# A change to a kernel

A Trainium2 kernel in raw Bass. Each change is traced through the code before it is run; then its result is given, and at the end why.

## The inputs

From the reference program:

~~~python
D_MODEL = 1024
BATCH = 1
SEQ = 256
DEPTH = 2
GRID_W = 64
CTX_LEN = 256
N_MIXERS = 4
Q_BLOCK = 128
ROPE_BASE = 10000.0
EPS = 1e-6
ADA_CHUNKS = 6
RET_HEADS = 4
RET_DK = D_MODEL // RET_HEADS
RET_DV = 2 * RET_DK
RET_CHUNK = 128
DIFF_HEADS = 8
DIFF_DH = D_MODEL // (2 * DIFF_HEADS)
DIFF_DV = 2 * DIFF_DH
NA_HEADS = 16
NA_DH = D_MODEL // NA_HEADS
NA_WIN_H = 8
NA_WIN_W = 16
MLA_HEADS = 16
MLA_Q_RANK = 256
MLA_KV_RANK = 128
MLA_NOPE = 64
MLA_ROPE = 32
MLA_V = 64
MLA_QK = MLA_NOPE + MLA_ROPE
FFN_HIDDEN = -(-8 * D_MODEL // (3 * 256)) * 256
CHUNK = 64
D_FF = 4096
LN_EPS = 1e-5
NORM_EPS = 1e-6
H_A = 4
DK_A = 128
DV_A = 128
CONV_K = 4
A_QK = H_A * DK_A
A_V = H_A * DV_A
H_B = 4
D_B = 128
B_PREV = 8
REL_CLIP = 128
B_W = H_B * D_B
H_C = 8
HKV_C = 2
G_C = H_C // HKV_C
D_C = 64
WINDOW = 128
C_PREV = WINDOW // CHUNK
C_Q = H_C * D_C
C_KV = HKV_C * D_C
N_BRANCH = 3
IN_SPLITS = (A_QK, A_QK, A_V, H_A, H_A, A_V, B_W, B_W, B_W, C_Q, C_KV, C_KV)
D_IN = sum(IN_SPLITS)
def setup_inputs(seed=0):
    out = dict(first_inputs(seed))
    for name, value in second_inputs(seed + 1).items():
        if name != "x":
            out[name + "_2"] = value
    return out
def setup_inputs(seed=0):
    import zlib
    import numpy as np
    out = dict(_drawn_inputs(seed))
    spreads = {}
    factors = {'ret_norm_g': 8.0,
     'diff_q_norm_g': 8.0,
     'diff_k_norm_g': 8.0,
     'diff_lambda': 8.0,
     'diff_subln_g': 25.116,
     'b_in_2': 8.0,
     'a_log_2': 4.779,
     'gdn_norm_g_2': 44.279,
     'rel_bias_2': 29.55,
     'sinks_2': 30.62,
     'b_gate_2': 8.0}
    for name, (base, spread) in spreads.items():
        noise = np.random.default_rng([zlib.crc32(name.encode()), seed]).standard_normal(out[name].shape)
        drawn = base * np.exp(spread * noise) if base else spread * noise
        out[name] = jnp.asarray(drawn.astype(out[name].dtype))
    for name, factor in factors.items():
        out[name] = (out[name] * factor).astype(out[name].dtype)
    return out
~~~

## The kernel

This version passes the check below. Parts that the changes do not touch are left out, as marked.

~~~python
import math
from contextlib import ExitStack
import numpy as np
import concourse.bass as bass
from concourse import mybir
F32 = mybir.dt.float32
F32R = mybir.dt.float32r
ALU = mybir.AluOpType
ACT = mybir.ActivationFunctionType
AX = mybir.AxisListType.X
P = 128
D = 1024
DC = D // P
T = 256
TT = 2 * T
CTX, LAT = slice(0, T), slice(T, TT)
EPS = 1e-6
LN_EPS = 1e-5
RET_H, RET_VB = 4, 4
FFN_B = 22
FF_B = 32
LAMBDA_INIT = 0.8 - 0.6 * math.exp(-0.3)
ALPHA = 4.0 ** 0.25
LAYERS2 = 2
# ... lines 25 to 30 stand in the diff
         ("w_out", 4, 4), ("ff2_in", 32, 32), ("ff2_out", 16, 4)]
N1 = sum(t for _, t, _ in FIRST)
G1 = sum(g for _, _, g in FIRST)
NL = sum(t for _, t, _ in LAYER)
GL = sum(g for _, _, g in LAYER)
NORMS = 4 + 3 * LAYERS2
TILES = N1 + LAYERS2 * NL + SPLIT
assert NL % 4 == 0 and GL % 2 == 0 and G1 % 2 == 0 and TILES % 4 == 0
# ... lines 39 to 45 left out
C_ADAB, C_RETG, C_DQG, C_DKG, C_SUB, C_COND = 0, 96, 112, 113, 114, 115
NCOL1 = 131
C_LN = [(0, 8), (16, 24), (32, 40)]
C_BIN, C_BG, C_CONV, C_GDN = 48, 77, 101, 149
NCOL2 = 150
R_VB, R_VC, R_BETA, R_A, R_ALOG, R_DT, R_SINK = 0, 512, 640, 644, 648, 652, 656
NROW2 = 664
def build(nc, ws, xt, col1, row1, col2, row2, relb, cst, ret_cst, ret_dist, c64, out):
    KB = 1024
    base = -(-nc.sbuf_base // 64) * 64
    def at(name, shape, kb, dtype=F32):
        return nc.alloc_sbuf_tensor_at(name, shape, dtype, offset=base + int(kb * KB) // 32 * 32)
    raw = at("raw", [P, RAW, 16, P], 0)
    w_lo = at("w_lo", [P, RAW, 16, P], 0, F32R)
    w_hi = at("w_hi", [P, SPLIT, 16, P], 32, F32R)
    X = at("X", [P, DC, TT], 48)
    h_hi = at("h_hi", [P, DC, TT], 64, F32R)
    h_lo = at("h_lo", [P, DC, TT], 80, F32R)
# ... lines 64 to 70 left out
    ident, ones, ones64, rot_ret, rot_diff, swap64 = (cs[:, i, :] for i in range(6))
# ... lines 72 to 75 left out
    silu_c = at("silu_c", [P, DC, 2], 103.1)
    parts_sum = at("parts_sum", [4, 2], 103.16)
    eps_col = at("eps_col", [P, 2], 103.44)
    lgam = at("lgam", [P, 8], 103.2)
    lam = at("lam", [P, 4], 103.3)
    small = at("small", [P, 16], 103.4)
    softx = at("softx", [P, 2, 16], 103.5)
    rr = at("rr", [P, TT], 104)
# ... lines 84 to 89 stand in the diff
    DM = at("DM", [P, RET_H, 4, T], AR + 64)
    rope_r = at("rope_r", [P, 2, 2, T], AR + 80)
    dist = at("dist", [P, 4, 4, T], AR + 32)
    expd = at("expd", [P, 2, 4, T], AR + 48)
    rtmp = at("rtmp", [P, 2, 2, T], AR + 84)
    att = at("att", [P, 2, 6, T], AR + 84)
    nrm = at("nrm", [P, 2, TT], AR + 96)
    y_hi = at("y_hi", [P, 16, TT], AR + 32, F32R)
# ... lines 98 to 105 left out
    V1 = at("V1", [P, 4, D], AR + 24)
# ... lines 107 to 165 left out
    mrg = X[:, :, CTX]
    m_hi = at("m_hi", [P, DC, T], AR + 76, F32R)
    m_lo = at("m_lo", [P, DC, T], AR + 84, F32R)
    with ExitStack() as ctx:
        ps = ctx.enter_context(nc.psum_tensor("ps", [P, 8, 512], F32))
        def sem(name):
            return ctx.enter_context(nc.semaphore(name))
        raw_full = [sem(f"raw_full{s}") for s in range(RAW)]
        (hi_done, lo_done, tile_used, sums_taken, mod_ready, tables_in, params_in, layer_used,
         x_in, silu_c_ready, operand_ready, silu_ready, gate_ready) = map(sem, (
            "hi_done", "lo_done", "tile_used", "sums_taken", "mod_ready", "tables_in", "params_in",
            "layer_used", "x_in", "silu_c_ready", "operand_ready", "silu_ready", "gate_ready"))
        (mean_ready, sq_ready, square_sum, std_ready, scaled, normed, lgam_exp, lgam_one,
         lgam_ln, decays_exp, decays_ready, lgam_ready) = map(sem, (
            "mean_ready", "sq_ready", "square_sum", "std_ready", "scaled", "normed",
# ... lines 181 to 203 left out
        waits_passed, ada_turned, cond_ready, cols_in, tables_ready, consts_in = map(sem, ("waits_passed", "ada_turned", "cond_ready", "cols_in", "tables_ready", "consts_in"))
        go_copied, block_ready = map(sem, ("go_copied", "block_ready"))
# ... lines 206 to 213 left out
        def tiles(phase, layer, eng, body, first=0, count=None, per=4):
            n0, _, total = PH[phase]
            count = total - first if count is None else count
            turns = count // per
# ... lines 218 to 223 left out
            for u in range(done, count):
                body(0, u, n0 + first + u, layer * (NL // 4))
        ADA_IN_BLOCK = [2, 3, 2, 3]
        ada_before = [ADA_FIRST + 10 * h + sum(ADA_IN_BLOCK[:q]) for h in range(RET_H) for q in range(4)]
        def query_cols(q):
            return slice(T + q * P, T + q * P + P) if q < 2 else slice((q - 2) * P, (q - 1) * P)
        def group(phase, layer, g):
            return layer * GL + g + PH[phase][1]
        def after_norm_input(q, mean=None):
            if mean is None:
                phase, n = {1: ("ret_out", 4), 2: ("ffn_out0", 2), 3: ("diff_out", 4)}[q]
# ... lines 235 to 237 left out
        def raw_slot(s):
            return s % RAW
        def pair(phase, g):
            return 2 * ((PH[phase][1] + g) % 2)
        HALVES = [slice(0, 64), slice(64, P)]
# ... lines 243 to 248 left out
        def _(sp):
            sp.dma_start(cols1[:], col1).then_inc(cols_in, 16)
            for n in range(RAW):
                sp.dma_start(raw[:, n], ws[n]).then_inc(raw_full[n], 16)
            sp.dma_start(X[:], xt).then_inc(x_in, 16)
            with sp.Fori(0, TILES // 4 - 1) as i:
                for u in range(4):
                    sp.wait_ge(tile_used, i * 4 + u + 1 + SPLIT)
                    sp.dma_start(raw[:, u], ws[bass.ds(i * 4 + u + 4, 1)].rearrange("a p b c -> (a p) b c")
                                 ).then_inc(raw_full[u], 16)
            sp.wait_ge(normed, DC * NORMS)
            sp.dma_start(out, X[:, :, LAT]).then_inc(out_done, 16)
            sp.wait_ge(out_done, 16)
        @block.gpsimd
# ... lines 263 to 268 stand in the diff
            for h in range(RET_H):
                pool.wait_ge(decays_exp, 2 * h + 2)
                pool.wait_ge(dist_in, 16)
                nc.gpsimd.tensor_tensor(expd[:], expd[:], dist[:, 2:4], ALU.mult)
                pool.drain()
                nc.gpsimd.tensor_tensor(DM[:, h], expd[:, 0], expd[:, 1], ALU.add).then_inc(decays_ready, 1)
            pool.wait_ge(sums_taken, group("ffn_out0", 0, 2) + 2)
            pool.dma_start(lamv[:], row1[:, 8:264].rearrange("p (a b) -> p a b", b=64)).then_inc(lam_in, 16)
# ... lines 277 to 296 left out
        def _(pe):
# ... lines 298 to 300 left out
            def product(out_, blk, s, rhs_hi, rhs_lo, start, stop):
                mm(out_, w_hi[:, s % SPLIT, blk], rhs_hi, start=start, stop=False)
                mm(out_, w_hi[:, s % SPLIT, blk], rhs_lo, start=False, stop=False)
                return mm(out_, w_lo[:, raw_slot(s), blk], rhs_hi, start=False, stop=stop)
            def product_rows(out_, blk, s, x_hi, x_lo, start, stop):
                mm(out_, x_hi, w_hi[:, s % SPLIT, blk], start=start, stop=False)
                mm(out_, x_hi, w_lo[:, raw_slot(s), blk], start=False, stop=False)
                return mm(out_, x_lo, w_hi[:, s % SPLIT, blk], start=False, stop=stop)
            def wait_tile(s, turn):
                pe.wait_ge(lo_done, turn * 4 + s + 1)
            def wide(phase, layer, rhs_hi, rhs_lo, width, first=0, count=None, ring=False, blocks=None):
# ... lines 312 to 314 left out
                def body(i, u, s, turn):
# ... lines 316 to 319 left out
                    for mi in range(2):
                        o = ps[:, b + mi, 0:TT] if width == TT else ps[:, b, mi * T:(mi + 1) * T]
                        for c in range(DC):
                            if blocks is not None and first + u == 0 and mi == 0:
                                pe.wait_ge(block_ready, blocks + c + 1)
                                pass_wait()
                            ins = product(o, mi * DC + c, s, rhs_hi[:, c, :], rhs_lo[:, c, :], c == 0, c == DC - 1)
                    ins.then_inc(tile_used, 1)
                tiles(phase, layer, pe, body, first, count)
            def values(phase, layer, x_hi, x_lo, nblk, first, count, after=None):
                def body(i, u, s, turn):
# ... lines 331 to 333 left out
                    for kb in range(nblk):
                        o = ps[:, b + kb // 2, (kb % 2) * T:(kb % 2 + 1) * T].rearrange("p (a b) -> p a b", b=P)
                        for c in range(DC):
                            tok = slice(kb * P, kb * P + P)
                            ins = product_rows(o, slice(c, 16, DC), s, x_hi[:, c, tok], x_lo[:, c, tok],
                                               c == 0, c == DC - 1)
                    ins.then_inc(tile_used, 1)
                    if after is not None:
                        after(u)
                tiles(phase, layer, pe, body, first, count, per=4 if after is None else 16)
            def deep(phase, layer, rhs_hi, rhs_lo, width, parts, complete):
                def body(i, u, s, turn):
                    wait_tile(s, turn)
                    q = u % parts
                    if q == 0:
                        pe.wait_ge(sums_taken, group(phase, layer, i * 2 + u // parts + 1))
                    if u == parts - 1:
                        pe.wait_ge(operand_ready, complete)
                        pass_wait()
                    b = pair(phase, u // parts)
                    for mi in range(2):
                        for c in range(DC):
                            ins = product(ps[:, b + mi, 0:width], mi * DC + c, s, rhs_hi[:, q * DC + c, :],
                                          rhs_lo[:, q * DC + c, :], q == 0 and c == 0, q == parts - 1 and c == DC - 1)
                    ins.then_inc(tile_used, 1)
                tiles(phase, layer, pe, body, per=2 * parts)
            def ffn_out(phase, cols):
                width = cols.stop - cols.start
                pe.wait_ge(sums_taken, group(phase, 0, 2))
                def body(first, last):
                    def run(i, u, s, turn):
# ... lines 365 to 371 left out
                        ins.then_inc(tile_used, 1)
# ... lines 373 to 377 left out
            def norm(q, cols, mean=None):
                width = cols.stop - cols.start
                if mean is not None:
                    pe.wait_ge(sums_taken, after_norm_input(q, mean))
                    for c in range(DC):
                        ins = mm(ps[:, 4, 0:width], ones, X[:, c, cols], start=c == 0, stop=c == DC - 1)
                    ins.then_inc(mean_ready, 1)
                for c in range(DC):
                    pe.wait_ge(sq_ready, q * DC + c + 1)
                    ins = mm(ps[:, 5, 0:width], ones, SQ[:, c, 0:width], start=c == 0, stop=c == DC - 1)
                ins.then_inc(square_sum, 1)
            pe.sem_inc(tile_used, SPLIT)
            def ada_rows(t, s, turn, bank_):
                wait_tile(s, turn)
                o = ps[0:4, bank_, 0:T].rearrange("p (a b) -> p a b", b=P)
                for c in range(DC):
                    mm(o, cond4[:, c, :], w_hi[:, s % SPLIT, c:16:DC, :], start=c == 0, stop=False)
                    ins = mm(o, cond4[:, c, :], w_lo[:, raw_slot(s), c:16:DC, :], start=False, stop=c == DC - 1)
                ins.then_inc(tile_used, 1)
            def ada_turn(t, bank_):
                pe.wait_ge(ada_taken, t + 1)
                for mi in range(2):
# ... lines 400 to 418 stand in the diff
            def rotated(r):
                if r == 0:
                    pe.wait_ge(sums_taken, group("ret_qkv", 0, 8) + 2)
                elif r >= 4:
                    pe.wait_ge(rot_taken, r - 3)
                mm(ps[:, 4 + r % 4, :].rearrange("p (a b) -> p a b", b=T), rot_ret, QK[:, 2 * r:2 * r + 2, LAT],
                   start=True, stop=True).then_inc(rot_ready, 1)
            values("ret_qkv", 0, h_hi, h_lo, 4, 8, 8, after=rotated)
            pe.wait_ge(sums_taken, group("ret_qkv", 0, 16) + 2)
            pe.wait_ge(rot_taken, 8)
            def ret_scores(h, part):
                if part == 0 and h:
                    pe.wait_ge(att_decayed, h)
                for kb in range(3 * part, 3 * part + 3):
# ... lines 433 to 437 left out
                if part:
                    ins.then_inc(att_ready, 1)
            def more_ada(t):
                s = PH["ada_rest"][0] + t - ADA_FIRST
                pe.wait_ge(ada_taken, t)
                ada_rows(t, s, 0, 3)
                if t > ADA_FIRST:
                    pe.wait_ge(mod_ready, t - 1)
# ... lines 446 to 480 left out
            pe.wait_ge(mod_ready, ADA_FIRST + ADA_REST - 1)
            ada_turn(ADA_FIRST + ADA_REST - 1, 7)
            head_turned(15)
            pe.wait_ge(ho_copied, 16)
            pe.wait_ge(mod_ready, ADA_FIRST + ADA_REST)
            wide("ret_g", 0, h_hi, h_lo, TT)
            deep("ret_out", 0, y_hi, y_lo, TT, 2, 2)
            norm(1, slice(0, TT))
            wide("ffn_in0", 0, h_hi, h_lo, TT, 0, 4, blocks=DC)
            pe.wait_ge(operand_ready, 3)
            wide("ffn_in0", 0, h_hi, h_lo, TT, 4)
            pe.wait_ge(operand_ready, 4)
            ffn_out("ffn_out0", slice(0, TT))
            norm(2, slice(0, TT))
            wide("diff_in", 0, h_hi[:, :, LAT], h_lo[:, :, LAT], T, 0, 4, blocks=2 * DC)
            pe.wait_ge(operand_ready, 5)
            wide("diff_in", 0, h_hi, h_lo, TT, 4, 4)
            values("diff_in", 0, h_hi, h_lo, 4, 8, 4)
# ... lines 499 to 549 left out
            pe.wait_ge(operand_ready, 6)
# ... lines 551 to 553 left out
            pe.wait_ge(operand_ready, 7)
            wide("ffn_in1", 0, h_hi[:, :, LAT], h_lo[:, :, LAT], T, 4, ring=True)
            pe.wait_ge(operand_ready, 8)
            ffn_out("ffn_out1", slice(0, T))
            with pe.Fori(0, LAYERS2) as layer:
                def have(k):
                    pe.wait_ge(operand_ready, layer * 7 + 9 + k)
# ... lines 561 to 571 left out
                def key_value(i, u, s, turn):
# ... lines 573 to 582 left out
                    ins.then_inc(tile_used, 1)
                tiles("w_in", layer, pe, key_value, 16, 1)
                def rates(i, u, s, turn):
# ... lines 586 to 595 left out
                    ins.then_inc(tile_used, 1)
# ... lines 597 to 610 left out
                def weights():
                    turn = layer * (NL // 4)
                    for k in range(12):
                        s = PH["w_gate"][0] + k
                        b = low_bank("w_gate", k)
                        for j in range(2 * DC):
# ... lines 617 to 622 left out
                            if j == 2 * DC - 1:
                                ins.then_inc(tile_used, 1)
                            yield
                    for u in range(4):
                        s = PH["w_br"][0] + u
                        br = u // 2 + 1
                        for j in range(16):
# ... lines 630 to 638 left out
                            if j == 15:
                                ins.then_inc(tile_used, 1)
# ... lines 641 to 788 left out
                for j in range(2):
                    ins = mm(ps[:, 2 + j, :], ones, osq[:, 2 * j:2 * j + 2, :], start=True, stop=True)
                ins.then_inc(go_sum, 1)
                products(20)
                def branch(i, u, s, turn):
                    wait_tile(s, turn)
                    for half in range(2):
# ... lines 796 to 802 left out
                        ins.then_inc(tile_used if half else half_done, 1)
# ... lines 804 to 807 left out
                norm(layer * 3 + 5, LAT, (layer, 1))
# ... lines 809 to 812 left out
                norm(layer * 3 + 6, LAT, (layer, 2))
        @block.scalar
        def _(act):
            fn = nc.scalar.activation
            def split_hi(s, turn):
                act.wait_ge(raw_full[raw_slot(s)], turn * 16 + 16 * (s // 4 + 1))
                act.wait_ge(tile_used, turn * 4 + s + 1)
                nc.scalar.copy(w_hi[:, s % SPLIT], raw[:, raw_slot(s)]).then_inc(hi_done, 1)
            def only_split(phase, layer, first=0, count=None, per=4):
                tiles(phase, layer, act, lambda i, u, s, turn: split_hi(s + SPLIT, turn), first, count, per)
            def logs_and_exps():
                nc.scalar.preload_act_table_set("natural_log_exp_and_others")
            def inverse_root(v):
                fn(v, v, ACT.Ln)
                act.drain()
                return fn(v, v, ACT.Exp, scale=-0.5)
            def norm(q, cols, gains, hi, mean=None, params=None):
                width = cols.stop - cols.start
                logs_and_exps()
                if params is not None:
                    act.wait_ge(params_in, params)
                if mean is None and q:
                    act.wait_ge(sums_taken, after_norm_input(q))
                for c in range(DC):
                    if mean is not None:
                        act.wait_ge(centred, mean * DC + c + 1)
                    fn(SQ[:, c, 0:width], X[:, c, cols], ACT.Square).then_inc(sq_ready, 1)
                act.wait_ge(square_sum, q + 1)
                j = 0 if mean is None else 1
                fn(rr[:, 0:width], ps[:, 5, 0:width], ACT.Ln, scale=1.0 / D, bias=eps_col[:, j:j + 1])
                act.drain()
                fn(rr[:, 0:width], rr[:, 0:width], ACT.Exp, scale=-0.5).then_inc(std_ready, 1)
                for c in range(DC):
                    act.wait_ge(scaled, q * DC + c + 1)
                    v = SQ[:, c, 0:width] if mean is None else X[:, c, cols]
                    for part, (gain, shift) in gains(c):
                        fn(v[:, part], v[:, part], ACT.Identity, bias=shift, scale=gain)
                    act.drain()
                    nc.scalar.copy(hi[:, c, :], v).then_inc(normed, 1)
            def ada_gains(layer, which, parts):
                def of(c):
                    return [(part, (mod[:, layer, 8 * (which + 1) + c, j:j + 1], mod[:, layer, 8 * which + c, j:j + 1]))
                            for part, j in parts]
                return of
            def ln_gains(j):
                def of(c):
                    g, b = C_LN[j]
                    return [(slice(0, T), (cols2[:, g + c:g + c + 1], cols2[:, b + c:b + c + 1]))]
                return of
            def swiglu(phase, layer, dst, width, number):
                def body(i, u, s, turn):
                    if width == T:
                        split_hi(s + SPLIT, turn)
                    b = pair(phase, u) if width == TT else bank(phase, u)
                    act.wait_ge(tile_used, turn * 4 + s + 1 + SPLIT)
                    act.wait_ge(sums_taken, group(phase, layer, i * 4 + u + 1))
                    fn(dst[:, u % 2, 0:width], ps[:, b, 0:width], ACT.Silu).then_inc(silu_ready, 1)
                    if width == TT:
                        split_hi(s + SPLIT, turn)
                tiles(phase, layer, act, body)
            both = [(CTX, 0), (LAT, 1)]
# ... lines 874 to 885 stand in the diff
            fn(small[:, 8:16], rr[:, 0:8], ACT.Ln).then_inc(lgam_ln, 1)
            def ret_decays(i, u, s, turn):
                split_hi(s + SPLIT, turn)
                h = u // 2
                if u == 1:
                    act.wait_ge(lgam_ready, 1)
                    act.wait_ge(dist_in, 16)
                if u % 2 == 1:
                    if h:
                        act.wait_ge(decays_ready, h)
                    for d in range(2):
                        fn(expd[:, d], dist[:, d], ACT.Exp, scale=lgam[:, 4 * d + h:4 * d + h + 1]
                           ).then_inc(decays_exp, 1)
            tiles("ret_qkv", 0, act, ret_decays, 0, 2 * RET_H, per=2 * RET_H)
            only_split("ret_qkv", 0, 2 * RET_H)
            logs_and_exps()
            def next_ada(t):
                split_hi(PH["ada_rest"][0] + t - ADA_FIRST + SPLIT, 0)
            def head_copy(j):
# ... lines 905 to 907 left out
                nc.scalar.copy(to, ps[:, 2, :].rearrange("p (x y c) -> p x y c", x=2, y=2)).then_inc(ho_copied, 1)
            for j in range(16):
# ... lines 910 to 913 left out
                fn(rstd, softx[:, j % 2, 7:8], ACT.Ln, bias=eps_col[:, 0:1])
                act.drain()
                fn(rstd, rstd, ACT.Exp, scale=-0.5).then_inc(ho_std, 1)
# ... lines 917 to 921 left out
            def gate_silu(i, u, s, turn):
                b = pair("ret_g", u)
                act.wait_ge(tile_used, turn * 4 + s + 1 + SPLIT)
                act.wait_ge(sums_taken, group("ret_g", 0, i * 4 + u + 2))
                fn(gs[:], ps[:, b:b + 2, :], ACT.Silu).then_inc(silu_ready, 1)
                split_hi(s + SPLIT, turn)
            tiles("ret_g", 0, act, gate_silu)
            only_split("ret_out", 0)
            act.wait_ge(mod_scaled, 2)
            norm(1, slice(0, TT), ada_gains(0, 3, both), h_hi)
            swiglu("ffn_in0", 0, fs, TT, 8)
            only_split("ffn_out0", 0, 0, 11)
            norm(2, slice(0, TT), ada_gains(1, 0, both), h_hi)
            only_split("diff_in", 0)
            logs_and_exps()
            act.wait_ge(lam_dot, 1)
            fn(lam[:, 0:2], lam[:, 0:2], ACT.Exp).then_inc(lam_exp, 1)
            act.wait_ge(qk_in, 1)
            for j in range(3):
                fn(SQ1[:, 4 * j:4 * j + 4], QK1[:, 4 * j:4 * j + 4], ACT.Square).then_inc(qk_sq, 1)
            for j in range(3):
                act.wait_ge(qk_sums_taken, 4 * j + 4)
                fn(R1[:, 4 * j:4 * j + 4], R1[:, 4 * j:4 * j + 4], ACT.Ln)
            act.drain()
            for j in range(3):
                fn(R1[:, 4 * j:4 * j + 4], R1[:, 4 * j:4 * j + 4], ACT.Exp, scale=-0.5).then_inc(qk_std, 1)
            def diff_copy(r):
# ... lines 949 to 952 left out
                nc.scalar.copy(PT1[:, h % 2, :, qb * P:qb * P + P], ps[:, r % 2, :].rearrange("p (a b) -> p a b", b=P)
                               ).then_inc(s_copied, 1)
            for r in range(16):
                act.wait_ge(s_max, r + 1)
                for m in range(2):
                    ins = fn(E1[:, r % 2, m], ps[:, 4 + 2 * (r % 2) + m, :], ACT.Exp, bias=softx[:, r % 2, 2 + m:3 + m],
                             scale=0.125, accum_out=softx[:, r % 2, 4 + m:5 + m])
# ... lines 960 to 964 left out
            fn(SO1[:], O1[:], ACT.Square).then_inc(so_sq, 1)
            act.wait_ge(so_var, 1)
            inverse_root(RO1[:]).then_inc(so_std, 1)
            only_split("diff_out", 0)
            norm(3, LAT, ada_gains(1, 3, [(slice(0, T), 1)]), h_hi[:, :, LAT])
            swiglu("ffn_in1", 0, fs, T, 30)
            only_split("ffn_out1", 0, 0, 11)
            with act.Fori(0, LAYERS2) as layer:
# ... lines 973 to 975 left out
                def in_split(i, u, s, turn):
                    split_hi(s + SPLIT, turn)
                    if u == 9:
                        act.wait_ge(za_in, layer + 1)
                        fn(za[:], za[:], ACT.Silu).then_inc(za_ready, 1)
                    elif u == 14:
# ... lines 982 to 984 left out
                        fn(NSQ[:], CV[:, 0:8], ACT.Square).then_inc(n_sq, 1)
                tiles("w_in", layer, act, in_split, per=32)
                act.wait_ge(conv_v, layer + 1)
                fn(CV[:, 8:12], CV[:, 8:12], ACT.Silu).then_inc(conv_silu, 1)
# ... lines 989 to 992 left out
                def gate_out(k, function):
                    s = PH["w_gate"][0] + k
                    b = low_bank("w_gate", k)
                    act.wait_ge(tile_used, weight_turn * 4 + s + 1 + SPLIT)
                    act.wait_ge(sums_taken, group("w_gate", layer, k + 2))
                    for mi in range(2):
                        blk = (2 * k + 8 + mi) % 24
                        ins = fn(gate[:, blk, :], ps[:, b, mi * T:mi * T + T], function,
                                 bias=cols2[:, C_BG + blk:C_BG + blk + 1])
# ... lines 1002 to 1010 left out
                for r in range(12):
                    act.wait_ge(b_max, layer * 12 + r + 1)
                    for qb in range(2):
                        ins = fn(TT2[:, r % 2, qb], TT2[:, r % 2, qb], ACT.Exp, bias=softx[:, r % 2, 2 + qb:3 + qb],
                                 scale=1.0 if r < 4 else 0.125, accum_out=softx[:, r % 2, 4 + qb:5 + qb])
# ... lines 1016 to 1020 left out
                    if r == 1:
                        act.wait_ge(g_lin, layer + 1)
                        fn(bt[:, 2], bt[:, 2], ACT.Exp)
                        fn(bt[:, 3, 0:4], rows2[:, R_ALOG:R_ALOG + 4], ACT.Exp).then_inc(g_exp, 1)
                    elif r == 3:
                        act.wait_ge(g_mid, layer + 1)
                        fn(bt[:, 5], bt[:, 4], ACT.Ln)
                        fn(bt[:, 0], bt[:, 0], ACT.Exp, scale=-1.0).then_inc(g_ln, 1)
# ... lines 1029 to 1038 left out
                fn(gsuf[:], gsuf[:], ACT.Exp).then_inc(gd_exp, 1)
                act.wait_ge(gd_kk, layer + 1)
                fn(gcb[:], ps[:, 2:4, :].rearrange("p b (a c) -> p (b a) c", c=CH), ACT.Exp)
                act.wait_ge(gd_diff, layer + 1)
                fn(DT[:], DT[:], ACT.Exp).then_inc(gd_decay, 1)
                gate_out(7, ACT.Identity)
                next_split(7)
                act.drain()
                fn(gate[:, 8:16], gate[:, 8:16], ACT.Sigmoid)
                fn(gate[:, 16:24], gate[:, 16:24], ACT.Sigmoid).then_inc(gates_ready, 1)
# ... lines 1049 to 1051 left out
                logs_and_exps()
# ... lines 1053 to 1055 left out
                fn(osq[:], oraw[:], ACT.Square).then_inc(go_sq, 1)
# ... lines 1057 to 1060 left out
                only_split("w_br", layer, 4)
                only_split("w_out", layer)
                norm(layer * 3 + 5, LAT, ln_gains(1), l_hi, layer * 3 + 1)
                swiglu("ff2_in", layer, gs2, T, 84)
                only_split("ff2_out", layer)
                norm(layer * 3 + 6, LAT, ln_gains(2), l_hi, layer * 3 + 2)
        @block.vector
        def _(dve):
            tt, ts, stt, copy = (nc.vector.tensor_tensor, nc.vector.tensor_scalar, nc.vector.scalar_tensor_tensor,
                                 nc.vector.tensor_copy)
            def split_lo(s, turn):
                dve.wait_ge(hi_done, turn * 4 + s + 1)
                tt(w_lo[:, raw_slot(s)], raw[:, raw_slot(s)], w_hi[:, s % SPLIT].bitcast(F32), ALU.subtract
                   ).then_inc(lo_done, 1)
            def each(phase, layer, take, first=0, count=None, per=4, split_first=False):
                def body(i, u, s, turn):
                    if split_first:
                        split_lo(s + SPLIT, turn)
                    dve.wait_ge(tile_used, turn * 4 + s + 1 + SPLIT)
                    take(i, u)
                    if not split_first:
                        split_lo(s + SPLIT, turn)
                tiles(phase, layer, dve, body, first, count, per)
            def halves(hi, lo, src):
                copy(hi, src)
                dve.drain()
                return tt(lo, src, hi.bitcast(F32), ALU.subtract)
            def norm(q, cols, hi, lo, mean=None):
                width = cols.stop - cols.start
                r = rr[:, 0:width]
                if mean is not None:
                    dve.wait_ge(mean_ready, mean + 1)
                    ts(r, ps[:, 4, 0:width], 1.0 / D, None, ALU.mult)
                    dve.drain()
                    for c in range(DC):
                        tt(X[:, c, cols], X[:, c, cols], r, ALU.subtract).then_inc(centred, 1)
                    dve.drain()
                dve.wait_ge(std_ready, q + 1)
                for c in range(DC):
                    v = SQ[:, c, 0:width] if mean is None else X[:, c, cols]
                    tt(v, X[:, c, cols], r, ALU.mult).then_inc(scaled, 1)
                v = SQ[:, :, 0:width] if mean is None else X[:, :, cols]
                for c in range(DC):
                    dve.wait_ge(normed, q * DC + c + 1)
                    ins = tt(lo[:, c, :], v[:, c, :], hi[:, c, :].bitcast(F32), ALU.subtract)
                    ins.then_inc(block_ready, 1)
                dve.drain()
                copy(small[:, 15:16], small[:, 14:15]).then_inc(operand_ready, 1)
            def swiglu(phase, layer, gates, prods, hi, lo, width, number):
# ... lines 1110 to 1117 left out
                           ).then_inc(sums_taken, 1)
                each(phase, layer, take, split_first=width == T)
                dve.drain()
                copy(small[:, 15:16], small[:, 14:15]).then_inc(operand_ready, 1)
            dve.sem_inc(sums_taken, 2)
            dve.sem_inc(layer_used, 1)
            nc.vector.memset(small[:], 0.0)
            nc.vector.memset(eps_col[:, 0:1], EPS)
# ... lines 1126 to 1140 stand in the diff
            def one_more(*chunks):
                dve.drain()
# ... lines 1143 to 1158 stand in the diff
            dve.wait_ge(lgam_exp, 1)
            ts(rr[:, 0:8], small[:, 0:8], 1.0, None, ALU.add).then_inc(lgam_one, 1)
            dve.wait_ge(lgam_ln, 1)
            ts(rr[:, 8:16], rr[:, 0:8], -1.0, 1e-30, ALU.add, ALU.max)
            dve.drain()
            nc.vector.reciprocal(rr[:, 8:16], rr[:, 8:16])
            dve.drain()
            tt(rr[:, 8:16], rr[:, 8:16], small[:, 0:8], ALU.mult)
            dve.drain()
            tt(small[:, 8:16], small[:, 8:16], rr[:, 8:16], ALU.mult)
            dve.drain()
            stt(lgam[:], lgam[:], 0.0, small[:, 8:16], ALU.min, ALU.subtract).then_inc(lgam_ready, 1)
            def take_qk(i, u):
                b = pair("ret_qkv", u)
                copy(QK[:, bass.ds(i * 8 + 2 * u, 2), :], ps[:, b:b + 2, :]).then_inc(sums_taken, 1)
            def take_v(i, u):
                b = pair("ret_qkv", u)
                dst = V[:, bass.ds(i * 2 + u // 2, 1), :, (u % 2) * T:(u % 2 + 1) * T]
                copy(dst.rearrange("p a b c -> p (a b) c"), ps[:, b:b + 2, :].rearrange("p b (a c) -> p (b a) c", c=T)
# ... lines 1178 to 1199 left out
            def next_ada(t):
                dve.wait_ge(tile_used, PH["ada_rest"][0] + t - ADA_FIRST + 1 + SPLIT)
                ada_copy(t, 3)
                if t > ADA_FIRST:
                    ada_add(t - 1, 7)
                split_lo(PH["ada_rest"][0] + t - ADA_FIRST + SPLIT, 0)
            decays(0)
            for j in range(16):
# ... lines 1208 to 1224 left out
                ts(nrm[:, j % 2], ps[:, j % 2, :], sx[:, 6:7], sx[:, 8:9], ALU.subtract, ALU.mult).then_inc(ho_normed, 1)
                if q % 2:
                    next_ada(t + 2)
            ada_add(ADA_FIRST + ADA_REST - 1, 7)
            one_more((0, 4), (1, 1), (1, 4))
# ... lines 1230 to 1242 left out
            copy(small[:, 15:16], small[:, 14:15]).then_inc(operand_ready, 1)
# ... lines 1244 to 1248 left out
            both = [(CTX, CTX, 0), (LAT, LAT, 1)]
# ... lines 1250 to 1284 left out
            copy(small[:, 15:16], small[:, 14:15]).then_inc(qk_in, 1)
# ... lines 1286 to 1290 left out
            for j in range(3):
                some, gain = slice(4 * j, 4 * j + 4), C_DKG if j else C_DQG
# ... lines 1293 to 1321 left out
            def diff_out_head(h):
                dve.wait_ge(so_ready, h + 1)
                copy(O1[:, h, :], ps[:, 2 + h % 2, 0:T]).then_inc(so_taken, 1)
# ... lines 1325 to 1341 left out
            halves(d_hi[:], d_lo[:], O1[:]).then_inc(operand_ready, 1)
# ... lines 1343 to 1352 left out
            for c in range(DC):
                copy(l_hi[:, c, :], X[:, c, LAT])
                dve.drain()
                tt(l_lo[:, c, :], X[:, c, LAT], l_hi[:, c, :].bitcast(F32), ALU.subtract).then_inc(block_ready, 1)
            dve.drain()
            copy(small[:, 15:16], small[:, 14:15]).then_inc(operand_ready, 1)
            with dve.Fori(0, LAYERS2) as layer:
# ... lines 1360 to 1395 left out
                def take_in(i, u):
# ... lines 1397 to 1416 left out
                    elif u == 16:
                        ts(kc[:, 0, :], ps[:, b, 0:T], cols2[:, C_BIN + 28:C_BIN + 29], None, ALU.add)
                        vv = ps[:, b, T:TT].rearrange("p (a c) -> p a c", c=P)
                        bias = rows2[:, R_VC:R_VC + P].unsqueeze(1).to_broadcast([P, 2, P])
# ... lines 1421 to 1427 left out
                    if u == 7:
                        dve.drain()
                        copy(small[:, 15:16], small[:, 14:15]).then_inc(za_in, 1)
                    elif u == 16:
                        dve.drain()
                        copy(small[:, 15:16], small[:, 14:15]).then_inc(kc_in, 1)
# ... lines 1434 to 1439 left out
                copy(small[:, 15:16], small[:, 14:15]).then_inc(ba_in, 1)
# ... lines 1441 to 1444 left out
                copy(kc[:, 1, :], ps[:, 2, 0:T]).then_inc(kswap_taken, 1)
# ... lines 1446 to 1558 left out
                copy(gsuf[:], ps[:, 4, 8:16]).then_inc(gd_taken, 1)
# ... lines 1560 to 1576 left out
                def part(t, g):
# ... lines 1578 to 1605 left out
                def early_branch(k):
# ... lines 1607 to 1611 left out
                    else:
                        dve.wait_ge(tile_used, layer * NL + PH["w_br"][0] + k // 2 + 1 + SPLIT)
                    branch_half(k)
                for lv in range(1, 6):
                    for g in range(2):
                        dve.wait_ge(inv_p, layer * 12 + lv * 2 + g + 1)
                        copy(part(Pm, g), sums_part(4 + 3 * g)).then_inc(inv_pc, 1)
# ... lines 1619 to 1631 left out
                    for g in range(2):
# ... lines 1633 to 1637 left out
                        else:
                            tt(TU[:, g, 1], TU[:, g, 1], sums_part(5 + g, T), ALU.subtract).then_inc(inv_next, 1)
# ... lines 1640 to 1644 left out
                copy(wT[:], ps[:, 4:6, :].rearrange("p b (a c) -> p (b a) c", c=CH)).then_inc(uw_taken, 1)
                dve.drain()
                next_split(11)
                for n in range(4):
# ... lines 1649 to 1653 left out
                    else:
                        copy(vnew[:, 0], u_n).then_inc(sc_v, 1)
# ... lines 1656 to 1669 left out
                copy(oraw[:], ps[:, 5:7, :].rearrange("p b (a c) -> p (b a) c", c=T)).then_inc(go_copied, 1)
# ... lines 1671 to 1683 left out
                halves(o_hi[:, 0:4, :], o_lo[:, 0:4, :], oA[:]).then_inc(operand_ready, 1)
# ... lines 1685 to 1687 left out
                def last_branch(i, u):
                    for k in (8 + 2 * u, 9 + 2 * u):
                        if k % 2 == 0:
                            dve.wait_ge(half_done, layer * 6 + k // 2 + 1)
                        else:
                            dve.wait_ge(tile_used, layer * NL + PH["w_br"][0] + k // 2 + 1 + SPLIT)
# ... lines 1694 to 1696 left out
                    if u == 1:
                        ins.then_inc(operand_ready, 1)
                tiles("w_br", layer, dve, lambda i, u, s, turn: (last_branch(i, u), split_lo(s + SPLIT, turn)), 4, 2)
                add_mix = scaled_sum("w_out", False, 1.0)
                each("w_out", layer, lambda i, u: add_mix(slice(2 * u, 2 * u + 2), bank("w_out", u)), per=8)
                dve.drain()
                norm(layer * 3 + 5, LAT, l_hi[:], l_lo[:], layer * 3 + 1)
# ... lines 1704 to 1706 left out
                norm(layer * 3 + 6, LAT, l_hi[:], l_lo[:], layer * 3 + 2)
                dve.drain()
                copy(small[:, 15:16], small[:, 14:15]).then_inc(layer_used, 1)
def blocks1024(w):
    return w.reshape(8, P, -1, 2, P).transpose(2, 1, 3, 0, 4).reshape(-1, P, 16, P)
def pairs1024(a, b):
    both = np.stack([a.reshape(8, P, -1, P), b.reshape(8, P, -1, P)], 0)
    return both.transpose(3, 2, 0, 1, 4).reshape(-1, P, 16, P)
def deep_blocks(w):
    return w.reshape(-1, 8, P, 4, 2, P).transpose(3, 0, 2, 4, 1, 5).reshape(-1, P, 16, P)
# ... lines 1717 to 1724 left out
def constants():
    i = np.arange(P)
    ident = np.eye(P)
    ones = np.ones((P, P))
# ... lines 1729 to 1751 left out
    cst = np.concatenate([ident, ones, ones64, partner(P), partner(32), swap, np.cos(ang), np.sin(ang),
# ... lines 1753 to 1771 left out
    c64 = np.concatenate([np.tile(np.concatenate(masks, 1), (2, 1)), same & (i[:, None] <= i[None]),
                          same & (i[:, None] > i[None])], 1).astype(np.float32)
    return cst, rope, dist, c64
def kernel(**inp):
    import concourse.bacc as bacc
    from concourse.bass_utils import run_bass_kernel_spmd
    a = {k: np.asarray(v) for k, v in inp.items()}
    f32 = np.float32
# ... lines 1780 to 1786 stand in the diff
    parts += ffn(0)
    parts += [blocks1024(a["diff_w_in"][0]), blocks1024(a["diff_w_out"][0])]
    parts += ffn(1)
    hid = FF_B * P
    for l in range(LAYERS2):
        for k in ("1", "2"):
            if k == "2":
                w = a["w_in_2"][l]
                small = np.zeros((D, 2 * P), f32)
                small[:, 0:8] = w[:, 1536:1544]
                parts.append(blocks1024(np.concatenate([w[:, :1536], w[:, 1544:], small], 1)))
                gates = blocks1024(a["w_gate_2"][l])
                parts += [gates[4:], gates[:4]]
                parts += [branch_blocks(a[f"w_br_{x}_2"][l]) for x in "bca"]
                parts.append(blocks1024(a["w_out_2"][l]))
            w = a[f"w_ff{k}_in_2"][l]
            parts.append(pairs1024(w[:, :hid], w[:, hid:]))
            parts.append(deep_blocks(a[f"w_ff{k}_out_2"][l]))
    parts.append(np.zeros((SPLIT, P, 16, P), f32))
    ws = np.concatenate(parts)
# ... lines 1807 to 1840 left out
    return got.transpose(1, 0, 2).reshape(D, T).T[None]
~~~

## The check

Each version is built for the chip and then run in the instruction-level simulator with its race detector on. The run must end, and the outputs must be finite and agree with the reference within bounds. A version can fail by a data race, a semaphore race, a deadlock, NaN or inf, wrong values, a read of memory that it has not written, or a refusal by the build. The simulator fills memory that was never written with NaN and refuses most reads of bytes that still belong to an earlier tile. The race detector takes semaphore waits and drains, with what follows from them, as order. Queue order serves between TensorE's matmuls and transposes, except in the row-tile case below; on another engine it does not order a compute instruction's write after an earlier compute instruction's read, whatever the distance. It also counts as data races, when nothing orders them, two engines on one PSUM bank and 32-partition quadrant, reads included; two matmuls from different row tiles of one tiling mode into one bank and quadrant; and two Pool instructions in which different Q7 cores both read or both write the same 16 partitions, the cores being counted from each operand's start partition. A wait on an engine's compute instruction covers its earlier compute instructions. Most reads of SBUF or PSUM bytes last written under another tensor's name are refused, padding included.

## Change 1, to the kernel above

~~~diff
--- before.py
+++ after.py
@@ -25,6 +25,7 @@
 CH = 64
 RAW, SPLIT = 4, 2
 ADA_FIRST, ADA_REST = 8, 40
+ADA_RAW = (0, 1, 6)
 FIRST = [("ada", ADA_FIRST, 0), ("ret_qkv", 16, 16), ("ada_rest", ADA_REST, 0), ("ret_g", 8, 8), ("ret_out", 8, 4), ("ffn_in0", 22, 22), ("ffn_out0", 11, 2),
          ("diff_in", 12, 12), ("diff_out", 4, 4), ("ffn_in1", 22, 22), ("ffn_out1", 11, 2)]
 LAYER = [("ff1_in", 32, 32), ("ff1_out", 16, 4), ("w_in", 18, 18), ("w_gate", 12, 12), ("w_br", 6, 12),
@@ -84,6 +85,8 @@
     ada_row = at("ada_row", [4, 2, T], 104)
     AR = 106
     cond4 = at("cond4", [P, DC, 4], 103.65, F32R)
+    cond_raw = at("cond_raw", [P, DC, 4], 103.8)
+    root0 = at("root0", [P, TT], AR + 16)
     SQ = at("SQ", [P, DC, TT], AR)
     QK = at("QK", [P, 16, TT], AR)
     V = at("V", [P, RET_H, 4, TT], AR + 32)
@@ -263,6 +266,7 @@
         def _(pool):
             pool.dma_start(cs[:], cst[:, 0:768].rearrange("p (a b) -> p a b", b=P)).then_inc(consts_in, 16)
             pool.dma_start(lgam[:], row1[:, 0:8]).then_inc(logit_in, 16)
+            pool.wait_ge(tile_used, ADA_FIRST - 1 + SPLIT)
             pool.dma_start(dist[:], ret_dist).then_inc(dist_in, 16)
             pool.dma_start(rope_r[:], ret_cst).then_inc(tables_in, 16)
             pool.dma_start(rope_d[:], cst[:, 768:1280].rearrange("p (a b) -> p a b", b=T)).then_inc(tables_in, 16)
@@ -400,19 +404,32 @@
                     ins = mm(ps[:, bank_, 2 * mi:2 * mi + 2], ada_row[:, t % 2, mi * P:mi * P + P],
                              parts_sum[:], start=True, stop=True)
                 ins.then_inc(ada_turned, 1)
+            def ada_rows_raw(t, bank_):
+                pe.wait_ge(raw_full[raw_slot(t)], 16 * (t // RAW + 1))
+                o = ps[0:4, bank_, 0:T].rearrange("p (a b) -> p a b", b=P)
+                for c in range(DC):
+                    ins = mm(o, cond_raw[:, c, :], raw[:, raw_slot(t), c:16:DC, :], start=c == 0, stop=c == DC - 1)
+                ins.then_inc(tile_used, 1)
             pe.wait_ge(cond_ready, 1)
             for t in range(ADA_FIRST):
+                if t == 4:
+                    pe.wait_ge(consts_in, 16)
+                    for c in range(DC):
+                        pe.wait_ge(sq_ready, c + 1)
+                        ins = mm(ps[:, 5, :], ones, SQ[:, c, :], start=c == 0, stop=c == DC - 1)
+                    ins.then_inc(square_sum, 1)
                 if t >= 2:
                     pe.wait_ge(ada_taken, t - 1)
-                ada_rows(t, t, 0, 4 + t % 2)
+                if t in ADA_RAW:
+                    ada_rows_raw(t, 3 + t % 2)
+                else:
+                    ada_rows(t, t, 0, 3 + t % 2)
                 if t == 1:
                     pe.wait_ge(tables_ready, 1)
                 if t:
                     ada_turn(t - 1, 6 + (t - 1) % 2)
             ada_turn(ADA_FIRST - 1, 7)
-            pe.wait_ge(consts_in, 16)
             pe.wait_ge(mod_ready, ADA_FIRST)
-            norm(0, slice(0, TT))
             wide("ret_qkv", 0, h_hi, h_lo, TT, 0, 4, blocks=0)
             pe.wait_ge(operand_ready, 1)
             wide("ret_qkv", 0, h_hi, h_lo, TT, 4, 4)
@@ -874,12 +891,34 @@
             act.wait_ge(cols_in, 16)
             fn(silu_c[:], cols1[:, C_COND:C_COND + 16].rearrange("p (a b) -> p a b", b=2), ACT.Silu
                ).then_inc(silu_c_ready, 1)
-            split_hi(0, 0)
-            split_hi(1, 0)
-            only_split("ada", 0)
+            def ada_hi(t, used, count):
+                act.wait_ge(raw_full[raw_slot(t)], 16 * (t // RAW + 1))
+                if used:
+                    act.wait_ge(tile_used, used + SPLIT)
+                nc.scalar.copy(w_hi[:, t % SPLIT], raw[:, raw_slot(t)]).then_inc(hi_done, count)
+            ada_hi(2, 0, 3)
+            ada_hi(3, 0, 1)
+            logs_and_exps()
             act.wait_ge(x_in, 16)
+            for c in range(DC):
+                fn(SQ[:, c, :], X[:, c, :], ACT.Square).then_inc(sq_ready, 1)
+            ada_hi(4, 3, 1)
+            ada_hi(5, 4, 1)
+            act.wait_ge(square_sum, 1)
+            fn(root0[:], ps[:, 5, :], ACT.Ln, scale=1.0 / D, bias=eps_col[:, 0:1])
+            act.drain()
+            fn(root0[:], root0[:], ACT.Exp, scale=-0.5).then_inc(std_ready, 1)
+            ada_hi(7, 6, 2)
+            ada_hi(8, 7, 1)
+            ada_hi(9, 8, 1)
             act.wait_ge(mod_scaled, 1)
-            norm(0, slice(0, TT), ada_gains(0, 0, both), h_hi)
+            act.wait_ge(mod_ready, ADA_FIRST)
+            for c in range(DC):
+                act.wait_ge(scaled, c + 1)
+                for part, (gain, shift) in ada_gains(0, 0, both)(c):
+                    fn(SQ[:, c, part], SQ[:, c, part], ACT.Identity, bias=shift, scale=gain)
+                act.drain()
+                nc.scalar.copy(h_hi[:, c, :], SQ[:, c, :]).then_inc(normed, 1)
             act.wait_ge(lgam_abs, 1)
             fn(small[:, 0:8], small[:, 0:8], ACT.Exp).then_inc(lgam_exp, 1)
             act.wait_ge(lgam_one, 1)
@@ -1126,15 +1165,16 @@
             nc.vector.memset(eps_col[:, 1:2], LN_EPS)
             dve.drain()
             dve.wait_ge(silu_c_ready, 1)
+            nc.vector.memset(cond_raw[:, :, 2:4], 0.0)
+            copy(cond_raw[:, :, 0:2], silu_c[:])
             halves(cond4[:, :, 0:2], cond4[:, :, 2:4], silu_c[:]).then_inc(cond_ready, 1)
-            split_lo(0, 0)
-            split_lo(1, 0)
             dve.wait_ge(consts_in, 16)
             tt(parts_sum[:], ident[0:4, 0:2], ident[0:4, 2:4], ALU.add).then_inc(tables_ready, 1)
             def ada_copy(t, bank_):
                 copy(ada_row[:, t % 2], ps[0:4, bank_, 0:T]).then_inc(ada_taken, 1)
             def ada_add(t, bank_):
                 dve.wait_ge(ada_turned, t + 1)
+                t = (t + 4) % 8 if t < ADA_FIRST else t
                 tt(mod[:].rearrange("p l c v -> p (l c) v")[:, 2 * t:2 * t + 2, :],
                    ps[:, bank_, 0:4].rearrange("p (a b) -> p a b", b=2),
                    cols1[:, 2 * t:2 * t + 2].unsqueeze(2).to_broadcast([P, 2, 2]), ALU.add).then_inc(mod_ready, 1)
@@ -1143,16 +1183,34 @@
                 for l, w in chunks:
                     ins = ts(mod[:, l, 8 * w:8 * w + 8, :], mod[:, l, 8 * w:8 * w + 8, :], 1.0, None, ALU.add)
                 ins.then_inc(mod_scaled, 1)
+            def ada_lo(t, count):
+                dve.wait_ge(hi_done, t + 1)
+                tt(w_lo[:, raw_slot(t)], raw[:, raw_slot(t)], w_hi[:, t % SPLIT].bitcast(F32), ALU.subtract
+                   ).then_inc(lo_done, count)
             for t in range(ADA_FIRST):
+                if t in (4, 5, 7):
+                    ada_lo(t, 2 if t == 7 else 1)
                 dve.wait_ge(tile_used, t + 1 + SPLIT)
-                ada_copy(t, 4 + t % 2)
+                ada_copy(t, 3 + t % 2)
                 if t:
                     ada_add(t - 1, 6 + (t - 1) % 2)
-                split_lo(t + SPLIT, 0)
+                if t < 2:
+                    ada_lo(t + 2, 1 if t else 3)
+                if t == 4:
+                    one_more((0, 1))
+                if t == 5:
+                    dve.wait_ge(x_in, 16)
+                    dve.wait_ge(std_ready, 1)
+                    for c in range(DC):
+                        tt(SQ[:, c, :], X[:, c, :], root0[:], ALU.mult).then_inc(scaled, 1)
             ada_add(ADA_FIRST - 1, 7)
-            one_more((0, 1))
-            dve.wait_ge(x_in, 16)
-            norm(0, slice(0, TT), h_hi[:], h_lo[:])
+            split_lo(ADA_FIRST, 0)
+            split_lo(ADA_FIRST + 1, 0)
+            for c in range(DC):
+                dve.wait_ge(normed, c + 1)
+                tt(h_lo[:, c, :], SQ[:, c, :], h_hi[:, c, :].bitcast(F32), ALU.subtract).then_inc(block_ready, 1)
+            dve.drain()
+            copy(small[:, 15:16], small[:, 14:15]).then_inc(operand_ready, 1)
             dve.drain()
             dve.wait_ge(logit_in, 16)
             stt(small[:, 0:8], lgam[:], -1.0, lgam[:], ALU.mult, ALU.min).then_inc(lgam_abs, 1)
@@ -1780,7 +1838,7 @@
     ada = np.concatenate([blocks1024(a["ada_w"][l]) for l in range(2)])
     ret_out = a["ret_w_out"][0].reshape(RET_H, 2, 2, P, D).transpose(1, 0, 2, 3, 4).reshape(-1, D)
     ret = blocks1024(a["ret_w_in"][0])
-    parts = [ada[:ADA_FIRST], ret[:16], ada[ADA_FIRST:], ret[16:], deep_blocks(ret_out)]
+    parts = [ada[4:8], ada[0:4], ret[:16], ada[ADA_FIRST:], ret[16:], deep_blocks(ret_out)]
     fh = FFN_B * P
     def ffn(l):
         return [pairs1024(a["ffn_w_in"][l][:, :fh], a["ffn_w_in"][l][:, fh:]), ffn_out_blocks(a["ffn_w_out"][l])]
~~~

### Trace

1. The diff in order.
 - `ADA_RAW = (0, 1, 6)` is new.
 - `cond_raw` (103.8 KB, 128 B) and `root0` (AR+16, 2 KB) are new.
 - Pool gets `wait_ge(tile_used, 9)` before its `dist` and rope DMAs.
 - PE: `ada_rows_raw` reads `raw` and `cond_raw`; the ones-times-SQ sum into bank 5 moves to t==4; row banks move from 4/5 to 3/4; the `consts_in` wait moves to t==4; `norm(0)` goes.
 - ACT: `ada_hi` replaces the splits, with `hi_done` increments of 3 and 2; squares, root and gains are written out.
 - DVE: `cond_raw` is filled, `ada_add` remaps t, `ada_lo` increments `lo_done` by 3 and 2, `one_more` moves to t==4, scaling moves to t==5, and the lo part is written out.
 - Host: tile order becomes `ada[4:8], ada[0:4]`.

2. Space. `cond4` starts at 106112 and ends at 106240. `cond_raw` starts at int(103.8*1024)//32*32 = 106272 and ends at 106400; `rr` starts at 106496. `softx` ends at 106112. No printed tensor overlaps. `root0` is at AR+16..18, right after SQ (AR..AR+16) and inside QK index 8. Some allocation lines are left out.

3. Counts of `hi_done`: tile 2 gives 3, tile 3 gives 4, tile 4 gives 5, tile 5 gives 6, tile 7 gives 8, tiles 8 and 9 give 9 and 10. `ret_decays` continues with tile 10. `lo_done`: tile 2 gives 3, then 4, 5, 6, tile 7 gives 8, and `split_lo(8)`, `split_lo(9)` give 9 and 10. `wait_tile(s)` needs s+1: 3, 4, 5, 6, 8. All agree, and each semaphore has one incrementing engine.

4. Does a raw tile get overwritten or read early? PE waits `raw_full[0]`>=16 for tile 0, `raw_full[1]`>=16 for tile 1 and `raw_full[2]`>=32 for tile 6. SP refills slot 0 (tile 4) at `tile_used`>=3, so tile 0 is used; slot 2 (tile 6) at >=5, so tile 2 is used; slot 2 again (tile 10) at >=9, so tile 6 is used. The DMA writes under the name `raw`, so tile 6 is not read under the stale name `w_lo`. No later DMA can satisfy an earlier wait, since each refill follows the use.

5. `w_hi` reuse. Tiles 2 and 3 are first users. `ada_hi(4, 3, 1)` waits `tile_used`>=5, tiles 0..2 used, and tile 2 held slot 0. `ada_hi(5, 4, 1)` waits 6, tile 3 used. `ada_hi(7, 6, 2)` waits 8, tile 5 used. `ada_hi(8, 7, 1)` waits 9; slot 0 was last tile 4's. `ada_hi(9, 8, 1)` waits 10, tile 7 used. DVE's reads of `w_hi` precede PE's use through `lo_done`. Closed.

6. Can the three engines lock at t=4..7? PE at t=4 needs squares (ACT, after `x_in`), then `lo_done`>=5. DVE at t=4 runs `ada_lo(4)` before waiting for tile 4. ACT reaches `ada_hi(4)` after the squares with tiles 0..2 done, and `ada_hi(5)` with tile 3 done, neither needing PE past t=3. `square_sum` comes before PE's tile-4 wait, so `std_ready` follows. DVE at t=5 issues `ada_lo(5)` first, then waits for tile 5, copies, and waits `std_ready`, which needs nothing from that DVE point on. `ada_hi(7)` needs tile 5, already enabled; DVE at t=7 gets `hi_done`=8. PE's tile 6 needs `ada_taken`>=5 only. The chain ends: ACT waits `mod_ready`>=8 after tile 9's split, and DVE's `ada_add(7)` precedes its `split_lo(8)`. Pool's wait for 9 holds back only `dist` and ropes; `consts_in` and `logit_in` were issued before it.

7. PSUM. Rows use bank 3 (t even) and 4 (t odd), turns use 6/7, the norm sum uses 5. The row write at t waits `ada_taken`>=t-1, so the copy of t-2 has read that bank. ACT alone reads bank 5, after `square_sum`. The Trainium skill says two engines collide per bank and quadrant; here no concurrent pair shares a bank. `ret_qkv` writes bank 3 after `ada_turn(7)` waited `ada_taken`>=8, and all copies are covered. Bank 4 had its norm-free use ended likewise.

8. Who writes `cond_raw` before PE reads it? `memset` of columns 2:4, copy of 0:2, then `halves(...)` increments `cond_ready`; a wait on that covers earlier DVE instructions. With zeros in rows 2 and 3, `parts_sum` (rows 0+2, 1+3) gives the exact full product. Operands are both fp32, out `[4, 2, 128]`, 256 columns in one bank: legal.

9. SQ and `root0`. ACT squares, PE reads by `sq_ready`, ACT waits `square_sum`, writes `root0`, drains, exponentiates, increments `std_ready`; DVE then overwrites SQ. That write follows PE's reads through the chain. ACT's gain on SQ follows `scaled`, the lo part follows `normed`. `eps_col`'s memset reaches ACT through `cond_ready` and the `tile_used` wait of `ada_hi(4)`. Using `root0` avoids `rr`, which shares bytes with `ada_row`. `rr` is next written by DVE for lgam, after `ada_turned`>=8 and two drains. QK[8] overwrites `root0` by a DVE copy; the later `dve.drain()` orders it after the scaling reads.

10. Values. New tile t=0 is `ada[4]`; the remap (0+4)%8 = 4 targets mod columns 8,9 and `cols1[:, 8:10]`. After `ada_add(3)` columns 8..15 are written, exactly chunk 1; `one_more((0, 1))` drains, then adds one. t=4..7 map to 0..3, columns 0..7, disjoint. Gains read `mod[:, 0, 8+c]` and shift `mod[:, 0, c]` after both `mod_scaled` and `mod_ready`>=8. Tiles from 8 on are unchanged.

11. Norm counters: 8 `sq_ready`, 1 `square_sum`, 1 `std_ready`, 8 `scaled`, 8 `normed`, 8 `block_ready`, 1 `operand_ready`, the same as `norm(0)` gave, so q=1 is aligned. PE's `ones` is covered by `consts_in` at t==4.

12. Are increments of 3 and 2 on compute instructions refused? The Trainium skill's constraint line says compute semaphores step by 1, but without saying that a build check refuses another number; the printed `pe.sem_inc(tile_used, SPLIT)` adds 2. This stays a small residual doubt.

13. Weighing: no step yields a fault. The riskiest new access is PE's read of `raw` slot 2 for tile 6, closed by `pe.wait_ge(raw_full[raw_slot(t)], 16 * (t // RAW + 1))` together with SP's `tile_used` wait. The forecast is a pass, with the increments above 1 and the left-out allocations as the remaining risk.

Verdict before the run: it passes the check (chance of passing: 86 in 100).

### Result

The version passed the check. It also gave the right result on a Trainium2 chip.

## Why change 1 passed

A near version deadlocked:

~~~text
DeadlockException: Deadlock detected!
simulate(): machine quiescent with 48 timeline(s) still parked — deadlock:
  core 0 I-11356: parked on SemWait { wait: SyncWait { sync_type: semaphore, id: 106, ant_name: Some("tile_used"), wait_mode: sem_ge_imm, wait_value: Some(5), wait_reg: None }, receive_overhead_ns: 8 }
  core 0 I-13319: parked on SemWait { wait: SyncWait { sync_type: semaphore, id: 106, ant_name: Some("tile_used"), wait_mode: sem_ge_imm, wait_value: Some(5), wait_reg: None }, receive_overhead_ns: 7 }
[cut]
~~~

From that version to this one:

~~~diff
--- before.py
+++ after.py
@@ -1184,7 +1184,11 @@
                     ins = ts(mod[:, l, 8 * w:8 * w + 8, :], mod[:, l, 8 * w:8 * w + 8, :], 1.0, None, ALU.add)
                 ins.then_inc(mod_scaled, 1)
+            def ada_lo(t, count):
+                dve.wait_ge(hi_done, t + 1)
+                tt(w_lo[:, raw_slot(t)], raw[:, raw_slot(t)], w_hi[:, t % SPLIT].bitcast(F32), ALU.subtract
+                   ).then_inc(lo_done, count)
             for t in range(ADA_FIRST):
                 if t in (4, 5, 7):
-                    split_lo(t, 0)
+                    ada_lo(t, 2 if t == 7 else 1)
                 dve.wait_ge(tile_used, t + 1 + SPLIT)
                 ada_copy(t, 3 + t % 2)
@@ -1192,5 +1196,5 @@
                     ada_add(t - 1, 6 + (t - 1) % 2)
                 if t < 2:
-                    split_lo(t + 2, 0)
+                    ada_lo(t + 2, 1 if t else 3)
                 if t == 4:
                     one_more((0, 1))
~~~

The easiest place to break is the `lo_done` count. Tiles 0, 1 and 6 go raw and get no hi or lo split, yet PE still asks by tile number: `pe.wait_ge(lo_done, turn * 4 + s + 1)`, which is 3, 4, 5, 6 and 8 for tiles 2, 3, 4, 5 and 7. In this version `ada_lo(t + 2, 1 if t else 3)` adds 3 and then 1, tiles 4 and 5 add 1 each, and tile 7 adds 2. The sums are 3, 4, 5, 6, 8, so every wait is met. `hi_done` is made up the same way, by `ada_hi(2, 0, 3)` and `ada_hi(7, 6, 2)`.

The near version called `split_lo`, which adds 1 per tile. After tiles 2 and 3 `lo_done` stood at 2, while PE's tile 2 needed 3. `tile_used` therefore stayed at 4: the SPLIT of 2 plus tiles 0 and 1.

The message's two waits on `tile_used` for 5 fit that. Likely they are two of three: ACT in `ada_hi(4, 3, 1)`, DVE at t=2, and SP's refill of slot 2. The message does not name the engines, and its rest is cut. The deciding rule is in the code: a `wait_ge` passes only when the increments reach its value.

The trace in hindsight. The forecast was right. Step 3 decided it: its `lo_done` sums 3, 4, 5, 6, 8 against `wait_tile` are exactly what the near version lacked, though the last step named the read of `raw` slot 2 as the riskiest place.

Step 6 is false in "PE's tile 6 needs `ada_taken`>=5 only": `ada_rows_raw` also waits `raw_full[2]`>=32. Step 4 has that wait, and the DMA is released at `tile_used`>=5, so the chain still ends.

Step 12's doubt is settled for this kernel: increments of 3 and 2 on ACT and DVE instructions built, passed and ran right on the chip, although the Trainium skill's page Trainium Kernel Development and Optimization says compute semaphores increment by 1. Step 2's doubt about left-out allocations showed no harm in this run.

To carry over. When some tiles skip a stage whose waits are numbered by tile, add up that stage's increments tile by tile and check that the remaining ones make up the skipped counts before the first wait that needs them.
